# A change to a kernel

A Trainium2 kernel in raw Bass. Each change is traced through the code before it is run; then its result is given, and at the end why.

## The inputs

From the reference program:

~~~python
D_MODEL = 1024
BATCH = 1
SEQ = 512
DEPTH = 2
HEAD_DIM = 64
N_HEADS_A = 6
DILATED_PATTERNS = ((128, 1), (512, 4), (2048, 16))
N_HEADS_B = 6
Q_LORA_RANK = 384
KV_LORA_RANK = 256
QK_NOPE_DIM = 64
QK_ROPE_DIM = 32
V_HEAD_DIM = 64
ROPE_BASE = 10000.0
MLA_Q_BLOCK = 128
N_HEADS_C = 4
GRID_W = 64
NA_ROWS = 8
NA_COLS = 16
NA_COL_BLOCK = 16
NA_COL_SPAN = 32
WIDTH_A = N_HEADS_A * HEAD_DIM
WIDTH_B = N_HEADS_B * V_HEAD_DIM
WIDTH_C = N_HEADS_C * HEAD_DIM
MIX_WIDTH = WIDTH_A + WIDTH_B + WIDTH_C
SPLIT_SIZES = (WIDTH_A, WIDTH_A, WIDTH_A, Q_LORA_RANK, KV_LORA_RANK, QK_ROPE_DIM, WIDTH_C, WIDTH_C, WIDTH_C)
IN_COLS = sum(SPLIT_SIZES)
D_FF = 2816
N_EXPERTS = 8
TOP_K = 2
D_FF_EXPERT = 3584
MOE_BLOCK = 128
RMS_EPS = 1e-6
NEG_INF = -1e30
kernel_name = "hybrid_dilated_mla_neighbourhood_moe_encoder"
_drawn_inputs = setup_inputs
def setup_inputs(seed: int = 0) -> dict:
    key = jax.random.key(seed)
    ks = jax.random.split(key, 24)
    f32 = jnp.float32
    n_dense = (DEPTH + 1) // 2
    n_moe = DEPTH // 2
    res = (2 * DEPTH) ** -0.5
    def normal(k, shape, fan_in, gain=1.0):
        return jax.random.normal(k, shape, f32) * (gain * fan_in ** -0.5)
    def norm_gain(k, shape):
        return 1.0 + 0.02 * jax.random.normal(k, shape, f32)
    return {
        "x": jax.random.normal(ks[0], (BATCH, SEQ, D_MODEL), f32),
        "g_mix": norm_gain(ks[1], (DEPTH, D_MODEL)),
        "w_in": normal(ks[2], (DEPTH, D_MODEL, IN_COLS), D_MODEL),
        "g_q": norm_gain(ks[3], (DEPTH, Q_LORA_RANK)),
        "g_kv": norm_gain(ks[4], (DEPTH, KV_LORA_RANK)),
        "w_uq": normal(ks[5], (DEPTH, Q_LORA_RANK, N_HEADS_B * (QK_NOPE_DIM + QK_ROPE_DIM)), Q_LORA_RANK),
        "w_ukv": normal(ks[6], (DEPTH, KV_LORA_RANK, N_HEADS_B * (QK_NOPE_DIM + V_HEAD_DIM)), KV_LORA_RANK),
        "rpb": 0.1 * jax.random.normal(ks[7], (DEPTH, N_HEADS_C, 2 * NA_ROWS - 1, 2 * NA_COLS - 1), f32),
        "g_out_a": norm_gain(ks[8], (DEPTH, WIDTH_A)),
        "g_out_b": norm_gain(ks[9], (DEPTH, WIDTH_B)),
        "g_out_c": norm_gain(ks[10], (DEPTH, WIDTH_C)),
        "w_o": normal(ks[11], (DEPTH, MIX_WIDTH, D_MODEL), MIX_WIDTH, res),
        "g_ffn": norm_gain(ks[12], (DEPTH, D_MODEL)),
        "w1": normal(ks[13], (n_dense, D_MODEL, D_FF), D_MODEL),
        "w3": normal(ks[14], (n_dense, D_MODEL, D_FF), D_MODEL),
        "w2": normal(ks[15], (n_dense, D_FF, D_MODEL), D_FF, res),
        "w_router": normal(ks[16], (n_moe, D_MODEL, N_EXPERTS), D_MODEL),
        "e_w1": normal(ks[17], (n_moe, N_EXPERTS, D_MODEL, D_FF_EXPERT), D_MODEL),
        "e_w3": normal(ks[18], (n_moe, N_EXPERTS, D_MODEL, D_FF_EXPERT), D_MODEL),
        "e_w2": normal(ks[19], (n_moe, N_EXPERTS, D_FF_EXPERT, D_MODEL), D_FF_EXPERT, res),
        "g_final": norm_gain(ks[20], (D_MODEL,)),
    }
def setup_inputs(seed=0):
    import zlib
    import numpy as np
    out = dict(_drawn_inputs(seed))
    spreads = {}
    factors = {'g_q': 5.59,
     'g_kv': 3.313,
     'g_out_a': 4.992,
     'g_out_b': 4.04,
     'g_out_c': 5.026,
     'g_ffn': 3.173,
     'g_final': 2.965}
    for name, (base, spread) in spreads.items():
        noise = np.random.default_rng([zlib.crc32(name.encode()), seed]).standard_normal(out[name].shape)
        drawn = base * np.exp(spread * noise) if base else spread * noise
        out[name] = __import__('jax').numpy.asarray(drawn.astype(out[name].dtype))
    for name, factor in factors.items():
        out[name] = (out[name] * factor).astype(out[name].dtype)
    return out
~~~

## The kernel

This version passes the check below. Parts that the changes do not touch are left out, as marked.

~~~python
from contextlib import ExitStack
import concourse.bass as bass
from concourse import mybir
F32 = mybir.dt.float32
F32R = mybir.dt.float32r
U32 = mybir.dt.uint32
I32 = mybir.dt.int32
ALU = mybir.AluOpType
ACT = mybir.ActivationFunctionType
AX = mybir.AxisListType
P = 128
SEQ, D, LAYERS = 512, 1024, 2
NT = SEQ // P
ND = D // P
HD = 64
HA, HB, HC = 6, 6, 4
NH = HA + HB + HC
RQ, RKV, ROPE = 384, 256, 32
QKB = HD + ROPE
WA, WB, WC = HA * HD, HB * HD, HC * HD
IN_COLS = 3 * WA + RQ + RKV + ROPE + 3 * WC
COL_QA, COL_KA, COL_VA = 0, WA, 2 * WA
COL_B = 3 * WA
COL_QC = COL_B + RQ + RKV + ROPE
COL_KC, COL_VC = COL_QC + WC, COL_QC + 2 * WC
DB = RQ + RKV + ROPE
DFF = 2816
NE, DFE = 8, 3584
# ... lines 29 to 32 left out
UNIT = 2 * P
NU = (2 * SEQ) // UNIT + NE - 1
PADW = 128
RING = 6144
# ... lines 37 to 39 left out
T_SIN = T_COS + NT * HB * 16
T_DIST = T_SIN + NT * HB * 16
# ... lines 42 to 46 left out
T_E = T_UNIT + NU * NE
# ... lines 48 to 67 left out
CH = DFF // UNIT
SLOPES = [2.0 ** (-8.0 * (h + 1) / HA) for h in range(HA)]
QSCALE = {"A": HD ** -0.5, "B": QKB ** -0.5, "C": HD ** -0.5}
ROT = 6
LAST_BANKS = [(2, 3, 4, 5), (0, 1, 2, 3)]
def front_jobs():
# ... lines 74 to 76 left out
        j += [(("cb", t - 1, i), "AD"[i]) for i in range(2)] if t else []
    j += [(("v", t, i), "AD"[i]) for t in range(NT - 1) for i in range(2)]
    j += [(("cT", t, i), "D") for t in range(NT) for i in range(2)]
# ... lines 80 to 87 stand in the diff
        p, k = g // 8, g % 8
        if p + 1 < len(PAIRS) and g != 1:
            j += prep_at(p + 1, k)
# ... lines 91 to 102 left out
def prep_jobs(p):
    if PAIRS[p][0] == "B":
        return [(("qk", p, w, i), "Q") for i in range(2) for w in range(2)]
    return [(("qk", p, w), "Q") for w in (1, 0)]
def prep_at(p, k):
    js = prep_jobs(p)
    at = [1, 3, 5, 7] if len(js) == 4 else [1, 3]
    return [js[at.index(k)]] if k in at else []
HIGH_AT = {1: [(1, 0)], 2: [(1, 1)], 3: [(0, 0), (0, 1)]}
LOW_AT = {1: [(1, 0)], 2: [(1, 1)], 3: [(0, 0)], 4: [(0, 1)]}
def parts_at(p, k, table):
    if PAIRS[p][0] == "B":
        return [name[2:] for name, _ in prep_at(p, k)]
    return table.get(k, [])
def dense_jobs():
    j = [((m, f), "AD"[m == "u"]) for f in range(FT) for m in ("g", "u")]
    j += [(("d", i, t), "D") for i in range(2) for t in range(NT)]
    return j
# ... lines 121 to 137 left out
IN_PARTS = [(l,) + part for l in range(LAYERS)
            for part in [("b", k) for k in range(ND)] + [("v", j) for j in range(4)] + [("uq", 0), ("uq", 1)]
            + [("qk", p, w) for p in (0, 1, 2, 6, 7) for w in (1, 0)]]
def in_part(*name):
    return IN_PARTS.index(name) + 1
IN_HIGH_AT = {3: ("qk", 2, 1), 5: ("qk", 2, 0), 26: ("qk", 6, 1), 30: ("qk", 6, 0), 44: ("qk", 7, 1), 46: ("qk", 7, 0)}
IN_LOW_AT = {5: ("qk", 2, 1), 7: ("qk", 2, 0), 28: ("qk", 6, 1), 32: ("qk", 6, 0), 45: ("qk", 7, 1), 47: ("qk", 7, 0)}
OUT_HIGH_AT = {54: 0, 56: 1, 58: 2, 60: 3}
OUT_LOW_AT = {56: 0, 58: 1, 60: 2, 62: 3}
class Jobs:
# ... lines 148 to 162 left out
    def filled(self, *name):
        return self.at[name] + 1
    def emptied(self, *name):
        return self.nth[self.at[name]]
def trunk(nc, a):
    J = Jobs()
    ctx = ExitStack()
    with ctx:
        def sb(name, cols, dt=F32, rows=P):
            return ctx.enter_context(nc.sbuf_tensor(name, [rows, cols], dt))
        def sem(name):
            return ctx.enter_context(nc.semaphore(name))
# ... lines 175 to 180 left out
        ring = sb("weight_ring", 2 * RING)
# ... lines 182 to 193 left out
        qk = part(2 * 2 * 2 * SEQ)
# ... lines 195 to 197 left out
        soft = part(7 * SEQ)
# ... lines 199 to 276 left out
        ring_slots = [ring[:, SLOT * i:SLOT * (i + 1)] for i in range(3)]
# ... lines 278 to 283 left out
        yT = A0[:, at:at + ND * UNIT].rearrange("p (k s) -> p k s", k=ND)
        at += ND * UNIT
        eh = A0[:, at:at + EHS * UNIT].rearrange("p (f s) -> p f s", f=EHS)
        at += EHS * UNIT
        esil = A0[:, at:at + 2 * UNIT].rearrange("p (b s) -> p b s", b=2)
        at += 2 * UNIT
# ... lines 290 to 292 left out
        hot = A0[:, at - 2 * UNIT - EHS * UNIT:at - 2 * UNIT].rearrange("p (t s) -> p t s", t=NT)
        XT = hT[:, 0:ND * UNIT].rearrange("p (k s) -> p k s", k=ND)
        back = [v.rearrange("p (n d) -> p n d", n=NT) for v in (slot_at[0], slot_at[2])]
        gate_rows = hT[:, ND * UNIT:ND * UNIT + NT * UNIT].rearrange("p (t s) -> p t s", t=NT)
        gate_cols = hT[:, ND * UNIT + NT * UNIT:].rearrange("p (r s) -> p r s", r=2)
# ... lines 298 to 305 left out
        logit, top, lot0, lot1, both = (rt(NT, NE) for _ in range(5))
# ... lines 307 to 309 left out
        gap, eg, den, g0, g1 = (rt(NT) for _ in range(5))
        tile_cnt = rt(NT, NE)
        cnt, more, units, incl, excl, first, tot = (rt(NE) for _ in range(7))
        past, owns, left = rt(NU, NE), rt(NU, NE), rt(NU, NE)
        planf = rt(3 * NU + 2)
# ... lines 315 to 318 left out
        plan = rt(3 * NU + 2).bitcast(I32)
        slot = rt(NT * 2).bitcast(U32)
        wr = rt(ND * NE).rearrange("p (k e) -> p k e", k=ND)
        rows_dram = nc.dram_tensor("rows_by_slot", [(NU + 2) * UNIT, D], F32).ap()
        x_dram = nc.dram_tensor("rows_between_layers", [SEQ, D], F32).ap()
        y_dram = nc.dram_tensor("results_by_slot", [(NU + 1) * UNIT, D], F32).ap()
        pad_dram = nc.dram_tensor("padded_bias", [GRID, LAYERS * HC * 15, PADW], F32).ap()
        loaded = [sem("ring_loaded_0"), sem("ring_loaded_1")]
        tab_in, gains_in = sem("tables_loaded"), sem("gains_loaded")
# ... lines 328 to 333 stand in the diff
        filled = sem("banks_filled")
        heads_high = sem("high_parts_of_heads_made")
        emptied = {"A": sem("banks_emptied_by_act"), "D": sem("banks_emptied_by_dve"), "X": sem("exponentials_done"),
# ... lines 337 to 340 left out
        rope_ready = sem("rope_done")
# ... lines 342 to 353 left out
        filled_before, router_in = sem("rows_filled_before_scatter"), sem("router_loaded")
# ... lines 355 to 368 left out
        def wsrc(ap, c0, n):
            return ap[:, c0:c0 + n].rearrange("(k p) c -> p k c", p=P)
        def entry(key, loads, last):
            entries.append((key, loads, last))
        for l in range(LAYERS):
            w_in, w_uq, w_ukv, w_o = (a[n][l] for n in ("w_in", "w_uq", "w_ukv", "w_o"))
            entry((l, "b"), [(0, 8, DB, wsrc(w_in, COL_B, DB))], (l, "cb", NT - 1, 1))
            entry((l, "v"), [(0, 8, WA, wsrc(w_in, COL_VA, WA)), (8 * WA, 8, WC, wsrc(w_in, COL_VC, WC))],
                  (l, "v", NT - 1, 1))
            entry((l, "uq"), [(0, 3, HB * QKB, wsrc(w_uq, 0, HB * QKB)),
                              (3 * HB * QKB, 2, HB * P, wsrc(w_ukv, 0, HB * P))], (l, "kvn", NT - 1, 1))
            entry((l, "qkA"), [(0, 8, 2 * WA, wsrc(w_in, COL_QA, 2 * WA))], (l, "qk", 2, 0))
            entry((l, "qkC"), [(0, 8, 2 * WC, wsrc(w_in, COL_QC, 2 * WC))], (l, "qk", 7, 0))
            for i in range(2):
                entry((l, "o", i), [(0, 8, 512, wsrc(w_o, 512 * i, 512))], (l, "op", NT - 1, i))
# ... lines 384 to 396 left out
        full_at = []
# ... lines 398 to 400 left out
        def wview(key, i=0):
            n = n_of[key]
            o, k, c, _ = entries[n][1][i]
            s = (n % 2) * RING + o
            return ring[:, s:s + k * c].rearrange("p (k c) -> p k c", k=k)
        def in_words(view, l, key, j, w=0):
            if key == "qk":
                n = n_of[(l, key + PAIRS[j][0])]
                _, k, c, _ = entries[n][1][0]
# ... lines 410 to 412 left out
            n = n_of[(l, key)]
            s, size = {"b": (j * DB, DB), "v": (j * 2 * (WA + WC), 2 * (WA + WC)),
                       "uq": (j * 3 * HB * QKB, (3 * HB * QKB, 2 * HB * P)[j % 2])}[key]
            s += (n % 2) * RING
            return view[:, s:s + size]
        def in_high_words(key, j, w=0):
            if key == "qk":
                return qk_parts[j > 0][:, w * ND * P:(w + 1) * ND * P].rearrange("p (k c) -> p k c", k=ND)
            if key == "uq":
                return uq_high[j][:, :]
            n = {"b": DB, "v": 2 * (WA + WC)}[key]
            return (b_high if key == "b" else v_high)[:, j * n:(j + 1) * n]
        def in_operands(l, key, i):
            o, k, c, _ = entries[n_of[(l, key)]][1][i]
            high = {"b": b_high, "v": v_high, "uq": uq_high[i]}[key]
            h = 0 if key == "uq" else o
            s = (n_of[(l, key)] % 2) * RING + o
# ... lines 430 to 440 left out
        def parts_free(engine, kind, j):
            if kind == "w" and j >= WS:
                engine.wait_ge(filled, J.filled(0, "gu"[(j - WS) % 2], (j - WS) // 2))
            elif kind == "v" and j < VS:
                engine.wait_ge(filled, J.filled(0, "u", FT - 2 if j < 2 else FT - 1))
            elif kind == "v" and j - VS == FT - 1:
                engine.wait_ge(filled, J.filled(0, "d", 0, NT - 1))
            elif kind == "v":
                engine.wait_ge(w2_used, j - VS + 1 - (j - VS >= FT))
        @block.sync
# ... lines 451 to 456 stand in the diff
                if n >= 2:
                    last_use = entries[n - 2][2]
                    if last_use[0] == "split":
                        sp.wait_ge(low_made, split_of(*last_use[1:]) + 1)
                    else:
# ... lines 462 to 467 stand in the diff
                        .then_inc(loaded[n % 2], 16)
                if key[1:] == ("o", 1):
                    for t in range(NT):
                        src = x_dram if key[0] else a["x"][0]
                        sp.dma_start(x3[:, t, :], src[t * P:(t + 1) * P, :]).then_inc(x_back[t], 16)
                if n == 0:
                    for t in range(2, NT):
                        sp.dma_start(x3[:, t, :], a["x"][0, t * P:(t + 1) * P, :]).then_inc(x_in[t], 16)
                    sp.dma_start(tab[:, T_COS:], a["tables"][:, T_COS:]).then_inc(tab_in, 16)
            L = LAYERS - 1
            def load_part(e, p):
                c, m = divmod(p, 3)
                if m < 2:
                    src = a[("e_w1", "e_w3")[m]][0][e][:, c * FC * P:(c + 1) * FC * P].rearrange("(k p) c -> p k c", p=P)
                    sp.dma_start(gate_up[p % SLOTS], src).then_inc(slot_in[p % SLOTS], 16)
                else:
                    src = a["e_w2"][0][e][c * FC * P:(c + 1) * FC * P, :].rearrange("(f p) c -> p f c", p=P)
                    sp.dma_start(down[p % SLOTS], src).then_inc(slot_in[p % SLOTS], 16)
            def slot_used(u, p):
                c, m = divmod(p, 3)
                sp.wait_ge(dn_done if m == 2 else gu_filled, u * FE + (c * FC + FC + GIVEN_GU))
            sp.wait_ge(pv_done, LAYERS * STEPS)
            load_part(0, 0)
            assert n_of[(L, "o", 0)] % 2 == 1
            sp.wait_ge(filled, J.filled(L, "op", NT - 1, 0))
            load_part(0, 1)
            sp.wait_ge(filled, J.filled(L, "op", NT - 1, 1))
            for p in range(2, SLOTS):
                load_part(0, p)
            sp.wait_ge(plan_ready, 1)
            n_units = sp.value_load(plan[0:1, 2 * NU:2 * NU + 1], min_val=1, max_val=NU)
            sp.dma_start(y_dram[bass.ds(n_units * UNIT, UNIT), :], a["x"][0][0:UNIT, :]).then_inc(idle_set, 16)
            with sp.Fori(0, NU) as u:
                with sp.If(u < n_units):
                    e = sp.value_load(plan[0:1, bass.ds(u, 1)], min_val=0, max_val=NE - 1)
                    nxt = sp.value_load(plan[0:1, bass.ds(u + 2 * NU + 1, 1)], min_val=0, max_val=NE - 1)
# ... lines 504 to 506 left out
                    with sp.If(u + 1 < n_units):
# ... lines 508 to 510 left out
                    sp.sem_inc(idle_set, 16)
                with sp.Else():
                    sp.dma_start(y_dram[bass.ds(u * UNIT + UNIT, UNIT), :], a["x"][0][0:UNIT, :]).then_inc(idle_set, 16)
            for t in range(NT):
                sp.wait_ge(fin_ready, t + 1)
                sp.dma_start(a["out"][0][t * P:(t + 1) * P, :], x3[:, t, :]).then_inc(out_done, 16)
            sp.wait_ge(out_done, 16 * NT)
        @block.gpsimd
        def _(pool):
# ... lines 520 to 523 left out
            pool.wait_ge(loaded[n_of[(0, "v")] % 2], full_at[n_of[(0, "v")]])
# ... lines 525 to 532 left out
            for l in range(LAYERS):
                if l:
                    for i in range(2):
                        for t in range(NT):
                            at = slice(i * 512, (i + 1) * 512)
                            pool.wait_ge(emptied["D"], J.emptied(l - 1, "d", i, t))
                            pool.dma_start(x_dram[t * P:(t + 1) * P, at], x3[:, t, at]).then_inc(x_saved[t], 16)
                for n in range(HA + HC):
                    if n == 0:
                        pool.wait_ge(lat_ready, l * NT + NT)
                    if l or n >= 2:
                        m = l * (HA + HC) + n - 2
                        ll, mm = divmod(m, HA + HC)
                        last = (mm if mm < HA else mm + HB) * NT + NT - 1
                        pool.wait_ge(emptied["D"], J.emptied(ll, "S", last))
# ... lines 548 to 555 left out
                    else:
# ... lines 557 to 562 left out
                                           .rearrange("p (a c) -> p a c", a=14), src).then_inc(strip_in, 16)
                        pool.wait_ge(strip_in, 32 * (l * HC + h + 1))
                        b3 = buf.rearrange("p (a c) -> p a c", a=14)
# ... lines 566 to 576 stand in the diff
            pool.wait_ge(filled_before, 16 * ((NU + 1) * UNIT // SEQ))
            pool.wait_ge(h_ready, 2 * LAYERS * NT)
            pool.wait_ge(slots_ready, 1)
            for t in range(NT):
                for j in range(2):
                    pool.indirect_dma_start(rows_dram, bass.IndirectOffsetOnAxis(ap=slot[:, 2 * t + j:2 * t + j + 1], axis=0),
                                            h4[:, t, :], None).then_inc(scattered, 16)
            pool.wait_ge(plan_ready, 1)
            n_units = pool.value_load(plan[0:1, 2 * NU:2 * NU + 1], min_val=1, max_val=NU)
            pool.wait_ge(scattered, 16 * 2 * NT)
            with pool.Fori(0, NU) as u:
                with pool.If(u < n_units):
                    pool.wait_ge(turned, u * 8 + 4)
                    pool.dma_start(rows, rows_dram[bass.ds(u * UNIT + 2 * UNIT, UNIT), :]
# ... lines 591 to 596 left out
            pool.wait_ge(idle_set, NU * 16 + 32)
# ... lines 598 to 605 left out
        def _(pe):
            pe.wait_ge(ident_in, 16)
            def take(*name):
                n = J.at[name]
                if n >= ROT:
                    pe.wait_ge(emptied[J.who[n - ROT]], J.nth[n - ROT])
                return ps[:, n % ROT, :]
            def arrived(key):
                n = n_of[key]
                pe.wait_ge(loaded[n % 2], full_at[n])
            def emptied_upto(*name):
                pe.wait_ge(emptied[J.who[J.at[name]]], J.emptied(*name))
            def turn(job, srcs):
# ... lines 619 to 622 left out
                last.then_inc(filled, 1)
            def first_latents(l, rows_high, rows_low, w):
                b = [take(l, "cb", 0, 0)[:, 0:RQ], take(l, "cb", 0, 1)[:, 0:RKV + ROPE]]
                w_high, w_low = w
                for k in range(ND):
                    pe.wait_ge(in_low, in_part(l, "b", k))
                    for i, cols in enumerate((slice(0, RQ), slice(RQ, DB))):
# ... lines 630 to 632 left out
                        if k == ND - 1:
                            last.then_inc(filled, 1)
            def rows_times(job, rows_high, rows_low, w, kt, c0, n):
# ... lines 636 to 641 left out
                last.then_inc(filled, 1)
            def out_times(l, t, i):
# ... lines 644 to 651 left out
                last.then_inc(filled, 1)
            def cols_times(job, w_high, w_low, ks):
# ... lines 654 to 659 left out
                if ND - 1 in ks:
                    last.then_inc(filled, 1)
# ... lines 662 to 672 left out
            def prep(l, name, ks=range(ND)):
                p, w = name[1], name[2]
                kind, pp = PAIRS[p]
                if kind == "B":
                    h = 2 * pp + name[3]
                    src = kvn4 if w else qn4
                    turn((l,) + name, [src[:, t, h, 0:QKB] for t in range(NT)])
                    return
                pe.wait_ge(in_low, in_part(l, "qk", p, w))
                cols_times((l,) + name, in_high_words("qk", p, w), in_words(ring_low, l, "qk", p, w), ks)
            def logits(t):
# ... lines 684 to 688 left out
                last.then_inc(filled, 1)
            for l in range(LAYERS):
# ... lines 691 to 715 left out
                for t in range(NT):
# ... lines 717 to 719 left out
                    for i in range(2):
                        rows_times((l, "qn", t, i), ch3[:, 0:3, at], cl3[:, 0:3, at], in_operands(l, "uq", 0), 3,
                                   3 * QKB * i, 3 * QKB)
# ... lines 723 to 727 left out
                for name, _ in prep_jobs(0):
                    prep(l, name)
                def scores(g):
# ... lines 731 to 733 left out
                    if t == 0:
                        for name, _ in prep_jobs(p):
                            if kind != "B" or name[3] == i:
                                emptied_upto(l, *name)
                    b = take(l, "S", g)
                    if kind == "B":
                        at = slice(t * P, (t + 1) * P)
                        q, k = qkh[0:QKB, p % 2, 0, i, at], qkh[0:QKB, p % 2, 1, i, :]
                        nc.tensor.matmul(b[:, :], q, kl4[0:QKB, p % 2, i, :], start=True, stop=False)
                        nc.tensor.matmul(b[:, :], ql4[0:QKB, p % 2, i, at], k, start=False, stop=False)
                        nc.tensor.matmul(b[:, :], q, k, start=False, stop=True).then_inc(filled, 1)
                        return
                    q = qkh[:, p % 2, 0, i, t * P:(t + 1) * P]
# ... lines 747 to 755 stand in the diff
                    kind, pp = PAIRS[p]
                    emptied_upto(l, "PT", g)
# ... lines 758 to 760 left out
                    for k in range(NT):
                        if kind == "B":
                            v = kvn4[:, k, 2 * pp + i, HD:160]
# ... lines 764 to 769 left out
                for g in range(STEPS):
# ... lines 771 to 773 left out
                    if p + 1 < len(PAIRS) and PAIRS[p + 1][0] == "B":
                        for name, _ in prep_at(p + 1, g % 8):
                            pe.wait_ge(rope_ready, l + 1)
                            prep(l, name)
                    elif p + 1 < len(PAIRS):
                        for name, _ in prep_at(p + 1, g % 8 + 1) if g else ():
                            prep(l, name, range(0, ND // 2))
                        for name, _ in prep_at(p + 1, g % 8) if g != 1 else ():
                            prep(l, name, range(ND // 2, ND))
# ... lines 783 to 806 left out
                if l == 0:
                    for j in range(2 * FT):
# ... lines 809 to 816 left out
                        last.then_inc(filled, 1)
                    for i in range(2):
# ... lines 819 to 827 left out
                        for f in range(FT - behind):
                            parts_made(max(split_of("v", i * FT + f), split_of("h", f)))
                            for t in range(NT):
# ... lines 831 to 833 left out
                                if f == FT - 1:
                                    last.then_inc(filled, 1)
                                elif t == NT - 1:
                                    last.then_inc(w2_used, 1)
                        if behind:
                            parts_made(len(SPLITS) - 1)
                            for t in range(NT):
                                for f in range(FT - behind, FT):
                                    last = product(f, t)
                                last.then_inc(filled, 1)
# ... lines 844 to 850 left out
            last.then_inc(filled, 1)
# ... lines 852 to 855 left out
            nc.tensor.matmul(b[:, P:P + NT * NE], ones, every, start=True, stop=True).then_inc(filled, 1)
            pe.wait_ge(emptied["D"], J.emptied(l, "rk"))
# ... lines 858 to 938 left out
            with nc.body("units_done", valid_engines=only_pe):
# ... lines 940 to 947 left out
                for half in range(2):
                    pe.wait_ge(turn_out, n_units * 8 + (4 + 2 * half + 2 + GIVEN_TURN))
# ... lines 950 to 979 left out
        def _(act):
            def bank(*name):
                act.wait_ge(filled, J.filled(*name))
                return ps[:, J.bank(*name), :]
# ... lines 984 to 991 left out
            def square(src, col, scratch=hr[:, 1, :]):
# ... lines 993 to 996 left out
                nc.scalar.activation(scratch[:, 0:n], src, ACT.Square, scale=n ** -0.5,
# ... lines 998 to 1002 left out
            def x_root(t, *scratch):
                square(x3[:, t, :], t, *scratch)
                own_root(t, t + 1)
            def group(l, i):
                c0, c1 = GROUPS[i]
                act.wait_ge(o_out, l * NH + c1 // HD)
# ... lines 1009 to 1014 left out
            def high_of_head(l, p, w, i):
                own = slice(i * HD, (i + 1) * HD)
                if PAIRS[p][0] == "B":
                    b = bank(l, "qk", p, w, i)
                    last = nc.scalar.copy(qkh[0:QKB, p % 2, w, i, :], b[0:QKB, :])
                elif w == 0:
                    b = bank(l, "qk", p, w)
                    last = nc.scalar.mul(qkh[own, p % 2, 0, i, :], b[own, :], QSCALE[PAIRS[p][0]])
                else:
                    b = bank(l, "qk", p, w)
                    for to in (slice(0, HD), slice(HD, P)):
                        last = nc.scalar.copy(qkh[to, p % 2, 1, i, :], b[own, :])
                last.then_inc(heads_high, 1)
# ... lines 1028 to 1038 stand in the diff
                    turned_high_parts(l, "hT", t)
                if t == 0:
                    for k in range(ND):
# ... lines 1042 to 1045 left out
                        in_high_part(l, "b", k)
                    if l:
                        turned_high_parts(l, "hT", 1)
                if t in (2, 3):
                    in_high_part(l, "v", 2 * t - 4)
                    in_high_part(l, "v", 2 * t - 3)
                if t:
                    copy_out(cn[:, t - 1, 0:RQ], (l, "cb", t - 1, 0), RQ)
            def out_high_part(l, i, j):
                n = n_of[(l, "o", i)]
                act.wait_ge(loaded[n % 2], full_at[n])
                if i == 0:
                    act.wait_ge(pv_done, l * STEPS + (HA + HB) * NT)
                nc.scalar.copy(o_high[i][j], out_words(ring, l, i, j)).then_inc(out_high, 1)
# ... lines 1060 to 1083 left out
            def expo(l, g):
                h, t = divmod(g, NT)
                act.wait_ge(nmax_ready, l * STEPS + g + 1)
                if l * STEPS + g >= 3:
                    ll, gg = divmod(l * STEPS + g - 3, STEPS)
                    act.wait_ge(filled, J.filled(ll, "PT", gg))
                if t == 0 and l * NH + h >= 2:
                    act.wait_ge(o_out, l * NH + h - 1)
                src = ps[:, J.bank(l, "S", g), :] if PAIRS[h // 2][0] == "B" else sc[:, g % 2, :]
                nc.scalar.activation(pr[:, g % 3, :], src, ACT.Exp, bias=nmx[:, g % 4:g % 4 + 1],
                                     accum_out=ls[:, h % 2, t:t + 1]).then_inc(emptied["X"], 1)
            for l in range(LAYERS):
                for t in range(NT):
                    if l:
                        act.wait_ge(emptied["D"], J.emptied(l - 1, "d", 1, t))
# ... lines 1099 to 1108 left out
                for t in range(NT - 1):
                    copy_out(vac3[:, t, 0:WA], (l, "v", t, 0), WA)
                    if t == 0:
                        in_high_part(l, "uq", 0)
                        in_high_part(l, "uq", 1)
                for t in range(NT):
# ... lines 1115 to 1133 stand in the diff
                        b = bank(l, "PT", g)
                        if l * STEPS + g >= 2:
                            act.wait_ge(pv_done, l * STEPS + g - 1)
# ... lines 1137 to 1141 left out
                    if g in (HA * NT + 4, (HA + HB) * NT + 4):
                        group(l, 0 if g < (HA + HB) * NT else 1)
                    if g in IN_HIGH_AT:
                        in_high_part(l, *IN_HIGH_AT[g])
# ... lines 1146 to 1156 left out
                for t in range(NT):
                    act.wait_ge(emptied["D"], J.emptied(l, "op", t, 1))
# ... lines 1159 to 1164 left out
                if l == 0:
                    for f in range(FT):
# ... lines 1167 to 1171 left out
                        if f >= 2:
                            act.wait_ge(emptied["D"], J.emptied(l, "u", f - 2))
# ... lines 1174 to 1182 left out
            n_units = act.value_load(plan[0:1, 2 * NU:2 * NU + 1], min_val=1, max_val=NU)
# ... lines 1184 to 1199 left out
            with act.Fori(0, NU) as u:
                with act.If(u < n_units):
                    for f in range(FE):
                        act.wait_ge(gu_filled, u * FE + (f + 1 + GIVEN_GU))
                        act.wait_ge(gu_free, u * FE + (f - 1 + GIVEN_FREE))
                        nc.scalar.activation(esil[:, f % 2, :], ps[:, f % 2, 0:UNIT], ACT.Silu).then_inc(e_silu, 1)
# ... lines 1206 to 1218 left out
        def _(dve):
            links = [0]
            def link(ins):
                links[0] += 1
                ins.then_inc(dve_link, 1)
                dve.wait_ge(dve_link, links[0])
            def bank(*name):
                dve.wait_ge(filled, J.filled(*name))
                return ps[:, J.bank(*name), :]
            def copy_out(dst, job, n=512):
                nc.vector.tensor_copy(dst, bank(*job)[:, 0:n]).then_inc(emptied["D"], 1)
# ... lines 1230 to 1296 left out
            def low_of_head(l, p, w, i):
                highs[0] += 1
                dve.wait_ge(heads_high, highs[0])
                own, other = slice(i * HD, (i + 1) * HD), slice((1 - i) * HD, (2 - i) * HD)
                if PAIRS[p][0] == "B":
                    b = bank(l, "qk", p, w, i)
                    low = (kl4 if w else ql4)[0:QKB, p % 2, i, :]
                    nc.vector.tensor_tensor(low, b[0:QKB, :], qkh[0:QKB, p % 2, w, i, :], ALU.subtract)\
                        .then_inc(emptied["Q"], 1)
                    return
                b = bank(l, "qk", p, w)
                high = qkh[own, p % 2, w, i, :]
                if w == 0:
                    last = nc.vector.scalar_tensor_tensor(out=qkh[other, p % 2, 0, i, :], in0=b[own, :],
                                                          scalar=QSCALE[PAIRS[p][0]], in1=high,
                                                          op0=ALU.mult, op1=ALU.subtract)
                else:
                    for to in (slice(0, HD), slice(HD, P)):
                        last = nc.vector.tensor_tensor(kl4[to, p % 2, i, :], b[own, :], high, ALU.subtract)
                if i:
                    last.then_inc(emptied["Q"], 1)
# ... lines 1318 to 1325 stand in the diff
                kind = PAIRS[h // 2][0]
                b = bank(l, "S", g)
                if l * STEPS + g >= 4:
# ... lines 1329 to 1332 left out
                else:
                    n = h if kind == "A" else h - HB
# ... lines 1335 to 1341 left out
                    dve.wait_ge(emptied["D"], J.emptied(l, "S", g))
                nc.vector.tensor_scalar(nmx[:, g % 4:g % 4 + 1], m, -1.0, None, ALU.mult).then_inc(nmax_ready, 1)
            def head_out(l, h):
# ... lines 1345 to 1347 left out
                link(nc.vector.reciprocal(rl[:, h % 2, :], ls[:, h % 2, :]))
                dve.wait_ge(pv_done, l * STEPS + NT * h + NT)
                c = ROPE if kind == "B" else HD * i
# ... lines 1351 to 1366 stand in the diff
            def low_part(kind, j):
                if (kind, j) not in SPLITS:
# ... lines 1369 to 1371 left out
                if kind == "h":
                    dve.wait_ge(emptied["D"], J.emptied(0, "u", j))
                    src, dst = hid[:, j, :], hl3[j]
                else:
# ... lines 1376 to 1382 left out
                    dve.wait_ge(loaded[e % 2], full_at[e])
# ... lines 1384 to 1390 left out
                if kind == "h" and j:
                    dve.wait_ge(filled, J.filled(0, "u", FT - 1))
# ... lines 1393 to 1404 left out
                    nc.vector.tensor_tensor(low, b, high[:, ks, at], ALU.subtract).then_inc(emptied["D"], 1)
            def in_low_part(l, key, j, w=0):
                dve.wait_ge(in_high, in_part(*((l, key, j, w) if key == "qk" else (l, key, j))))
                nc.vector.tensor_tensor(in_words(ring_low, l, key, j, w), in_words(ring, l, key, j, w),
                                        in_high_words(key, j, w), ALU.subtract).then_inc(in_low, 1)
            def out_low_part(l, i, j):
                dve.wait_ge(out_high, out_part(l, i, j))
                nc.vector.tensor_tensor(out_words(ring_low, l, i, j), out_words(ring, l, i, j), o_high[i][j],
# ... lines 1413 to 1428 left out
            for l in range(LAYERS):
                def latent(t):
                    copy_out(cn[:, t, RQ:DB], (l, "cb", t, 1), RKV + ROPE)
# ... lines 1432 to 1439 left out
                dve.wait_ge(emptied["A"], J.emptied(l, "cb", NT - 1, 0))
                dve.wait_ge(emptied["D"], J.emptied(l, "cb", NT - 1, 1))
# ... lines 1442 to 1454 left out
                for t in range(1, NT - 1):
                    copy_out(vac3[:, t, WA:WA + WC], (l, "v", t, 1), WC)
# ... lines 1457 to 1463 stand in the diff
                for w in (1, 0):
                    in_low_part(l, "qk", 0, w)
                for t in range(NT):
                    for i in range(2):
                        b = bank(l, "kvn", t, i)[:, 0:3 * P].rearrange("p (h w c) -> p h w c", h=3, w=2)
                        kv = kvn4[:, t, 3 * i:3 * i + 3, :]
                        nc.vector.tensor_copy(kv[:, :, 0:HD], b[:, :, 0, :])
# ... lines 1471 to 1489 stand in the diff
                    if g % 2 == 1:
                        b = bank(l, "PT", g)
                        if l * STEPS + g >= 2:
                            dve.wait_ge(pv_done, l * STEPS + g - 1)
                        nc.vector.tensor_copy(pt[:, 1, :], b).then_inc(emptied["D"], 1)
                    if g % NT == 2 and g > 2:
                        head_out(l, g // NT - 1)
                    if g // 8 + 1 < len(PAIRS):
                        prep_low(l, g // 8 + 1, [g % 8])
# ... lines 1499 to 1524 left out
                if l == 0:
                    nc.vector.memset(small[:, 255:256], 0.0).then_inc(gains_free, 1)
                    for f in range(FT):
# ... lines 1528 to 1532 left out
                        dve.wait_ge(emptied["A"], J.emptied(l, "g", f))
# ... lines 1534 to 1544 left out
            dve.wait_ge(emptied["D"], J.emptied(l, "lt"))
# ... lines 1546 to 1564 left out
            V.tensor_copy(tile_cnt, b[:, P:P + NT * NE].rearrange("p (t e) -> p t e", t=NT)).then_inc(emptied["D"], 1)
            dve.wait_ge(emptied["D"], J.emptied(l, "rk"))
# ... lines 1567 to 1586 left out
            V.tensor_scalar(slot, slotf.rearrange("p t j -> p (t j)"), float(UNIT), None, ALU.add).then_inc(slots_ready, 1)
# ... lines 1588 to 1606 left out
            dve.wait_ge(emptied["D"], J.emptied(l, "rk"))
# ... lines 1608 to 1625 left out
            with dve.Fori(0, NU) as u:
                with dve.If(u < n_units):
                    for f in range(FE):
                        dve.wait_ge(e_silu, u * FE + (f + 1))
                        dve.wait_ge(dn_done, u * FE + (f - EHS + 1 + GIVEN_GU))
                        tt(eh[:, f % EHS, :], ps[:, f % 2, UNIT:2 * UNIT], esil[:, f % 2, :], ALU.mult).then_inc(gu_free, 1)
# ... lines 1632 to 1641 left out
            def last_sum(half, t):
                dve.wait_ge(last_summed, NT * half + t + 1)
# ... lines 1644 to 1695 left out
~~~

## The check

Each version is built for the chip and then run in the instruction-level simulator with its race detector on. The run must end, and the outputs must be finite and agree with the reference within bounds. A version can fail by a data race, a semaphore race, a deadlock, NaN or inf, wrong values, a read of memory that it has not written, or a refusal by the build. The simulator fills memory that was never written with NaN and refuses most reads of bytes that still belong to an earlier tile. The race detector takes semaphore waits and drains, with what follows from them, as order. Queue order serves between TensorE's matmuls and transposes, except in the row-tile case below; on another engine it does not order a compute instruction's write after an earlier compute instruction's read, whatever the distance. It also counts as data races, when nothing orders them, two engines on one PSUM bank and 32-partition quadrant, reads included; two matmuls from different row tiles of one tiling mode into one bank and quadrant; and two Pool instructions in which different Q7 cores both read or both write the same 16 partitions, the cores being counted from each operand's start partition. A wait on an engine's compute instruction covers its earlier compute instructions. Most reads of SBUF or PSUM bytes last written under another tensor's name are refused, padding included.

## Change 1, to the kernel above

~~~diff
--- before.py
+++ after.py
@@ -80,8 +80,8 @@
     j += [(("v", NT - 1, i), "AD"[i]) for i in range(2)]
     j += [(("qn", t, i), "A") for t in range(NT) for i in range(2)]
     j += [(("kvn", t, i), "D") for t in range(NT) for i in range(2)]
-    j += prep_jobs(0) + prep_at(1, 1)
-    j += [(("S", 0), "D"), (("S", 1), "D")]
+    j += prep_jobs(0)
+    j += [(("S", 0), "D"), (("S", 1), "D")] + prep_at(1, 1)
     for g in range(STEPS):
         if g + 2 < STEPS:
             j.append((("S", g + 2), "X" if PAIRS[(g + 2) // 8][0] == "B" else "D"))
@@ -328,6 +328,7 @@
         x_in = [sem(f"x_loaded_{t}") for t in range(NT)]
         x_saved, x_back = ([sem(f"x_{what}_{t}") for t in range(NT)] for what in ("saved", "reloaded"))
         in_high, in_low = sem("high_parts_of_w_in_made"), sem("low_parts_of_w_in_made")
+        first_in = sem("first_half_of_latent_weights_loaded")
         ident_in, mix_in = sem("identity_loaded"), sem("first_gain_loaded")
         act_link = sem("act_order")
         rpb_in, pad_set, pad_out = sem("position_bias_loaded"), sem("pad_set"), sem("pad_stored")
@@ -451,6 +452,9 @@
         def _(sp):
             sp.dma_start(x3[:, 0, :], a["x"][0, 0:P, :]).then_inc(x_in[0], 16)
             sp.dma_start(tab[:, 0:T_COS], a["tables"][:, 0:T_COS]).then_inc(ident_in, 16)
+            half = ND // 2 * P
+            sp.dma_start(ring[:, 0:ND // 2 * DB].rearrange("p (k c) -> p k c", k=ND // 2),
+                         wsrc(a["w_in"][0][0:half, :], COL_B, DB)).then_inc(first_in, 16)
             sp.dma_start(g_mix, a["g_mix"][0].partition_broadcast(P)).then_inc(mix_in, 16)
             sp.dma_start(x3[:, 1, :], a["x"][0, P:2 * P, :]).then_inc(x_in[1], 16)
             for n, (key, loads, last) in enumerate(entries):
@@ -462,6 +466,8 @@
                         sp.wait_ge(filled, J.filled(*last_use))
                 if key[1:] == ("o", 1):
                     sp.wait_ge(pv_done, key[0] * STEPS + STEPS - 6)
+                if n == 0:
+                    loads = [(half // P * DB, ND // 2, DB, wsrc(a["w_in"][0][half:, :], COL_B, DB))]
                 for (o, k, c, src) in loads:
                     s = (n % 2) * RING + o
                     sp.dma_start(ring[:, s:s + k * c].rearrange("p (k c) -> p k c", k=k), src)\
@@ -566,11 +572,12 @@
                         cm = tab[:, T_CMASK:T_CMASK + GRID].unsqueeze(1).to_broadcast([P, 14, GRID])
                         nc.gpsimd.tensor_tensor(b3, b3, cm, ALU.add).then_inc(strip_ready, 1)
                 if l == 0:
-                    for i in range((NU + 1) * UNIT // SEQ):
-                        pool.dma_start(rows_dram[UNIT + i * SEQ:UNIT + (i + 1) * SEQ, :], a["x"][0]).then_inc(filled_before, 16)
                     pool.wait_ge(gains_free, 1)
                     for dst, src in layer_gains(1):
                         pool.dma_start(dst, src.partition_broadcast(P)).then_inc(gains_in, 16)
+                    pool.wait_ge(filled, J.filled(0, "g", 2))
+                    for i in range((NU + 1) * UNIT // SEQ):
+                        pool.dma_start(rows_dram[UNIT + i * SEQ:UNIT + (i + 1) * SEQ, :], a["x"][0]).then_inc(filled_before, 16)
             pool.wait_ge(y_ready, LAYERS * NT)
             pool.dma_start(wr, a["w_router"][0].rearrange("(k p) e -> p k e", p=P)).then_inc(router_in, 16)
             pool.dma_start(g_mix, a["g_final"].partition_broadcast(P)).then_inc(final_gain, 16)
@@ -747,9 +754,11 @@
                     nc.tensor.matmul(b[:, :], q, kl4[:, p % 2, i, :], start=True, stop=False)
                     nc.tensor.matmul(b[:, :], q, qkh[:, p % 2, 1, i, :], start=False, stop=True).then_inc(filled, 1)
                 for name, _ in prep_at(1, 1):
-                    prep(l, name)
+                    prep(l, name, range(0, ND // 2))
                 scores(0)
                 scores(1)
+                for name, _ in prep_at(1, 1):
+                    prep(l, name, range(ND // 2, ND))
                 def weigh(g):
                     h, t = divmod(g, NT)
                     p, i = divmod(h, 2)
@@ -1028,11 +1037,13 @@
             def prep_high(l, p, ks):
                 for k in ks:
                     for w, i in parts_at(p, k, HIGH_AT):
-                        if (p, w) != (1, 1):
-                            high_of_head(l, p, w, i)
+                        high_of_head(l, p, w, i)
             def in_high_part(l, key, j, w=0):
                 n = n_of[(l, key + (PAIRS[j][0] if key == "qk" else ""))]
-                act.wait_ge(loaded[n % 2], full_at[n])
+                if (l, key) == (0, "b") and j < ND // 2:
+                    act.wait_ge(first_in, 16)
+                else:
+                    act.wait_ge(loaded[n % 2], full_at[n])
                 nc.scalar.copy(in_high_words(key, j, w), in_words(ring, l, key, j, w)).then_inc(in_high, 1)
             def first_norm_turned(l, t):
                 if 2 <= t < NT:
@@ -1115,19 +1126,17 @@
                     turned_high_parts(l, "cT", t)
                 copy_out(vac3[:, NT - 1, 0:WA], (l, "v", NT - 1, 0), WA)
                 act.wait_ge(emptied["D"], J.emptied(l, "cT", 0, 0))
-                for w in (1, 0):
-                    in_high_part(l, "qk", 0, w)
                 for t in range(NT):
                     for i in range(2):
                         b = bank(l, "qn", t, i)
                         nc.scalar.mul(qn4[:, t, 3 * i:3 * i + 3, :], b[:, 0:3 * QKB], QSCALE["B"])\
                             .then_inc(emptied["A"], 1)
                 for w in (1, 0):
+                    in_high_part(l, "qk", 0, w)
+                for w in (1, 0):
                     in_high_part(l, "qk", 1, w)
                 prep_high(l, 0, range(8))
                 expo(l, 0)
-                for i in range(2):
-                    high_of_head(l, 1, 1, i)
                 expo(l, 1)
                 for g in range(STEPS):
                     if g % 2 == 0:
@@ -1318,8 +1327,7 @@
             def prep_low(l, p, ks):
                 for k in ks:
                     for w, i in parts_at(p, k, LOW_AT):
-                        if (p, w) != (1, 1):
-                            low_of_head(l, p, w, i)
+                        low_of_head(l, p, w, i)
             highs = [0]
             def row_max(l, g):
                 h, t = divmod(g, NT)
@@ -1351,16 +1359,13 @@
                 o = ps[:, ROT + h % 2, :].rearrange("p (t c) -> p t c", t=NT)[:, :, c:c + HD]
                 r = rl[:, h % 2, :].unsqueeze(2).to_broadcast([P, NT, HD])
                 nc.vector.tensor_tensor(on[:, :, h * HD:(h + 1) * HD], o, r, ALU.mult).then_inc(o_out, 1)
-            def rotate(x1, x2, cos, sin, n):
-                w = [sc_flat[:, i * 384:i * 384 + n * 16].rearrange("p (n c) -> p n c", c=16) for i in range(2)]
-                w += [st_flat[:, i * 384:i * 384 + n * 16].rearrange("p (n c) -> p n c", c=16) for i in range(2)]
+            def rotate(x1, x2, cos, sin, n, scratch):
+                w = [scratch[:, i * 384:i * 384 + n * 16].rearrange("p (n c) -> p n c", c=16) for i in range(4)]
                 for dst, s, f in ((w[0], x1, cos), (w[1], x2, sin), (w[2], x1, sin), (w[3], x2, cos)):
                     last = nc.vector.tensor_tensor(dst, s, f, ALU.mult)
                 link(last)
                 nc.vector.tensor_tensor(x1, w[0], w[1], ALU.subtract)
                 return nc.vector.tensor_tensor(x2, w[2], w[3], ALU.add)
-            sc_flat = soft[:, 5 * SEQ:7 * SEQ]
-            st_flat = soft[:, 3 * SEQ:5 * SEQ]
             def add_to_x(l, job, t, i):
                 xs = x3[:, t, 512 * i:512 * i + 512]
                 nc.vector.tensor_tensor(xs, bank(l, *job), xs, ALU.add).then_inc(emptied["D"], 1)
@@ -1457,7 +1462,7 @@
                 kr = cn[:, :, RQ + RKV:DB]
                 cosk = tab[:, T_COS:T_SIN].rearrange("p (t h c) -> p t h c", t=NT, h=HB)[:, :, 0, :]
                 sink = tab[:, T_SIN:T_DIST].rearrange("p (t h c) -> p t h c", t=NT, h=HB)[:, :, 0, :]
-                link(rotate(kr[:, :, 0:16], kr[:, :, 16:32], cosk, sink, NT))
+                link(rotate(kr[:, :, 0:16], kr[:, :, 16:32], cosk, sink, NT, soft[:, 3 * SEQ:7 * SEQ]))
                 for t in range(NT):
                     turned_low_parts(l, "cT", t)
                 copy_out(vac3[:, NT - 1, WA:WA + WC], (l, "v", NT - 1, 1), WC)
@@ -1471,19 +1476,18 @@
                         nc.vector.tensor_copy(kv[:, :, QKB:160], b[:, :, 1, :]).then_inc(emptied["D"], 1)
                 for w in (1, 0):
                     in_low_part(l, "qk", 1, w)
-                prep_low(l, 0, range(8))
                 for t in range(NT):
                     nc.vector.tensor_copy(kvn4[:, t, :, HD:QKB], kr[:, t, :].unsqueeze(1).to_broadcast([P, HB, ROPE]))
                 dve.wait_ge(emptied["A"], J.emptied(l, "qn", NT - 1, 1))
                 q3 = qn.rearrange("p (n c) -> p n c", c=QKB)
                 cosq = tab[:, T_COS:T_SIN].rearrange("p (n c) -> p n c", c=16)
                 sinq = tab[:, T_SIN:T_DIST].rearrange("p (n c) -> p n c", c=16)
-                rotate(q3[:, :, HD:HD + 16], q3[:, :, HD + 16:QKB], cosq, sinq, NT * HB).then_inc(rope_ready, 1)
+                rotate(q3[:, :, HD:HD + 16], q3[:, :, HD + 16:QKB], cosq, sinq, NT * HB, soft[:, 0:3 * SEQ])\
+                    .then_inc(rope_ready, 1)
+                prep_low(l, 0, range(8))
                 dve.wait_ge(rope_ready, l + 1)
                 row_max(l, 0)
                 row_max(l, 1)
-                for i in range(2):
-                    low_of_head(l, 1, 1, i)
                 for g in range(STEPS):
                     if g + 2 < STEPS:
                         row_max(l, g + 2)
~~~

### Trace

1. The hunks in order.
 - Job list: `prep_at(1, 1)`, the job `("qk",1,1)`, moves from before `("S",0)` to after `("S",1)`. This shifts bank numbers and `filled` counts.
 - New semaphore `first_in`, and an SP load of `ring[:, 0:4*DB]`. The n == 0 load becomes the second half only.
 - Pool: the `rows_dram` fill moves after the gains loads, behind `filled` for `("g",2)`.
 - PE: `prep` of `qk 1 1` is split into ks 0..3 before the two scores and ks 4..7 after.
 - ACT: `prep_high` loses its `(1, 1)` exception, `in_high_part` gets the `first_in` wait, `in_high_part qk 0` moves after the `qn` copies, and the two explicit `high_of_head(l, 1, 1, i)` go.
 - DVE: the same exception goes from `prep_low`, `rotate` takes a scratch (`soft[:, 3*SEQ:7*SEQ]` or `soft[:, 0:3*SEQ]`), `prep_low(l, 0, ...)` moves after the query rotation, and the two explicit `low_of_head(l, 1, 1, i)` go.

2. Half load of the latent weights. Row chunks k = 0..3 fill columns 0..4*DB, and the second load starts at offset `half // P * DB` = 4*DB, so the two are disjoint and complete. The replaced list has one load, as the entry had, so `loaded[0]` still gets one 16 for it. ACT waits `first_in` 16 for j < 4 and `loaded` for j >= 4. DVE reads the ring words after `in_high`, which follows those waits. Closed.

3. Pool fill. Could the wait on `filled` for `("g",2)` block something PE needs to reach it? The wait sits at the end of the l == 0 pass, after all its strips. PE's first gate products need parts from ACT and DVE and weights from SP, none of which the printed lines tie to `filled_before`. The consumer waits `filled_before` with the same total as before. Closed on the printed lines.

4. Rotation scratch. Four pieces of 384 columns make 1536 = 3*SEQ, so the query rotation fits in `soft[:, 0:3*SEQ]`; the key rotation uses 1536 of 2048. The exact names over `soft` are left out. If `soft[:, 0:3*SEQ]` is `pr`, its next writer is ACT `expo(l, 0)`, which waits `nmax_ready`, incremented by DVE after `dve.wait_ge(rope_ready, l + 1)`. In layer 1 the earlier readers of `pr` on PE precede `pv_done`, which `head_out` awaits. Only the last of the rotation's instructions carries `rope_ready`, and a wait on it covers the earlier ones. Closed.

5. ACT's reordering of `in_high_part qk 0` after the `qn` copies. DVE's `in_low_part(l, "qk", 0, w)` now waits longer. The `qn` copies need PE's `qn` products, whose `cT` predecessors DVE has emptied before that point, so there is no cycle here. The `in_high` order stays qk 0 1, qk 0 0, qk 1 1, qk 1 0, as `IN_PARTS` has it.

6. `filled` counts. PE issues S0, S1, then the second half of `qk 1 1`, whose `last.then_inc` fires only with `ND - 1 in ks`. That matches the new list. The `heads_high` order on ACT and on DVE is (1,0), (1,1), (0,0), (0,1) for pair 0, then the same for pair 1. Both match.

7. Bank rotation around the moved job. Let K be the index of the last `kvn` job. Then `qk 0 1` = K+1, `qk 0 0` = K+2, S0 = K+3, S1 = K+4, `qk 1 1` = K+5. The loop appends `S(g+2)`, then `prep_at` except at g = 1; the `PT` line itself is left out, but PT g is a job of step g. So S2 = K+6, PT0 = K+7, S3 = K+8, PT1 = K+9, S4 = K+10, PT2 = K+11.
 `take` waits when n >= ROT: `pe.wait_ge(emptied[J.who[n - ROT]], J.nth[n - ROT])` with ROT = 6. For PT2 this is job K+5, `qk 1 1`, emptied by "Q". The early take of `qk 1 1` itself needs K-1, a `kvn` bank, and passes.

8. When is `qk 1 1` emptied now? For a pair not of kind B, as here, `emptied["Q"]` rises in `low_of_head` only `if i:`, so it takes (w, i) = (1, 1). `LOW_AT = {1: [(1, 0)], 2: [(1, 1)], ...}` with `prep_low(l, g // 8 + 1, [g % 8])` puts that at DVE step g = 2. There DVE has `row_max(4)`, which needs S4 = K+10, filled before PT2. DVE then stops at `dve.wait_ge(heads_high, highs[0])` until ACT has made the high part of (1, 1).

9. When does ACT make it? `HIGH_AT = {1: [(1, 0)], 2: [(1, 1)], ...}` puts it at k = 2. The loop's own call of `prep_high` is in the omitted lines; the loop body opens, however, with `if g % 2 == 0:` and `b = bank(l, "PT", g)`. At g = 2 this is `act.wait_ge(filled, J.filled(l, "PT", 2))`, ahead of anything else of that step. The only calls before the loop are `prep_high(l, 0, range(8))`, `expo(l, 0)` and `expo(l, 1)`, none of which touches pair 1. At ACT step 1 only (1, 0) is due, if the call uses the step's own k as DVE's does.

10. Do the three waits close a cycle? PE at PT2 waits `emptied["Q"]` for `qk 1 1`. DVE at g = 2 would give it, but waits `heads_high` for (1, 1). ACT at g = 2 would give that, but first waits PT2 on `filled`. PE is in order, so no later job can satisfy ACT. Could a different place of PT in the list save it? If PT g lagged one step, S5 would be the job six after `qk 1 1` and still come before PT2, so PE would stop there likewise.

11. Was this cycle absent before? Earlier, `qk 1 1` stood at K+3 and was emptied through the explicit `high_of_head` and `low_of_head` calls before the loop. Later pairs are unaffected: `qk 2 1` is job m at g = 9, then PT9 m+1, S12 m+2, PT10 m+3, S13 m+4, PT11 m+5, S14 m+6. Its emptying at step 10 depends on PT10 only, three places on, so no cycle arises. Only pair 1, filled ahead of step 0 yet emptied at step 2, is six places behind.

12. Weighing. The load split, pool order, scratch and counts close. The bank cycle at layer 0, step 2 holds on every schedule, provided ACT's hidden `prep_high` call follows the PT copy with index g % 8, which the tables and DVE's call support. Forecast: PE, ACT and DVE stop waiting on one another.

Verdict before the run: it deadlocks (chance of passing: 9 in 100).

### Result

The version deadlocked.

~~~text
DeadlockException: Deadlock detected!
simulate(): machine quiescent with 46 timeline(s) still parked — deadlock:
  core 0 I-1382: parked on SemWait { wait: SyncWait { sync_type: semaphore, id: 130, ant_name: Some("head_parts_split"), wait_mode: sem_ge_imm, wait_value: Some(3), wait_reg: None }, receive_overhead_ns: 29 }
  core 0 I-20879: parked on SemWait { wait: SyncWait { sync_type: semaphore, id: 125, ant_name: Some("banks_filled"), wait_mode: sem_ge_imm, wait_value: Some(59), wait_reg: None }, receive_overhead_ns: 4 }
  core 0 I-22904: parked on SemWait { wait: SyncWait { sync_type: semaphore, id: 126, ant_name: Some("high_parts_of_heads_made"), w
~~~

## Trying a fix

Step 10 found this: `head_parts_split` >= 3 is PE's wait for `qk 1 1`, the third "Q" job; `banks_filled` >= 59 is likely ACT's for PT2; `high_parts_of_heads_made` is DVE's, its value cut off. Both halves of (w=1) must be handled at step 1, before PT2.

~~~diff
--- before.py
+++ after.py
@@ -109,6 +109,6 @@
     at = [1, 3, 5, 7] if len(js) == 4 else [1, 3]
     return [js[at.index(k)]] if k in at else []
-HIGH_AT = {1: [(1, 0)], 2: [(1, 1)], 3: [(0, 0), (0, 1)]}
-LOW_AT = {1: [(1, 0)], 2: [(1, 1)], 3: [(0, 0)], 4: [(0, 1)]}
+HIGH_AT = {1: [(1, 0), (1, 1)], 3: [(0, 0), (0, 1)]}
+LOW_AT = {1: [(1, 0), (1, 1)], 3: [(0, 0)], 4: [(0, 1)]}
 def parts_at(p, k, table):
     if PAIRS[p][0] == "B":
~~~

At step 1 neither ACT nor DVE needs PT2, so `qk 1 1` is emptied before PE needs its bank. Part order and semaphore totals stay. Later pairs already read this filled bank at step 1, and the two heads lie in different quadrants. The left-out ACT call could still be indexed or placed differently, and the deadlock may have hidden a race over the rotation scratch. Passing is likely. Chance of passing: 85 in 100.

The patched version passed the check.

The run confirms that making and emptying both parts of `qk 1 1` at step 1 breaks the circle; the patched version was not run on a chip. It cures the fault. "must be handled at step 1" is false: ACT may make both high parts at any point after pair 0's high parts and before its wait for PT2, step 0 included. DVE's `LOW_AT` need not change for this circle: once ACT makes (1, 1) at step 1, DVE can empty it at step 2, where `row_max` needs S4, filled before PT2. That ACT is free at step 1 was a guess at left-out lines. Pairs 2, 6 and 7 needlessly lose the spread of these parts over steps 1 and 2.

## Why change 1 failed

The rule that decides the case is the code's: in-order engines must not wait on semaphores in a circle, and `take` with `ROT = 6` ties each job to the emptying of the job six places earlier. Before the change, explicit `high_of_head` and `low_of_head` calls ahead of the loop freed the bank. A chip would hang as well, since the Trainium skill's page on debugging hangs lists unsatisfiable semaphore waits as a cause (not run).

The trace in hindsight. The forecast was right, and by the real cause. Steps 7 to 10 decided it; PT2's place and the ACT call rested on left-out lines. The repair, which changes only the steps that `parts_at` gives, supports the call.

Step 11 is false in "S13 m+4, PT11 m+5, S14 m+6": `prep_at(2, 3)` puts `qk 2 0` at m+5, so PT11 is m+6. PT11 itself then waits for `qk 2 1`, but in the failing version its emptying still needs only PT10, at m+3, so no cycle arises there.

Step 4 is false in "the key rotation uses 1536 of 2048": n = `NT` = 4 gives 64 columns in each of four pieces, 256 in all, reaching column 1216.

Step 9 is false in "The only calls before the loop": ACT also calls `in_high_part(l, "qk", 1, w)` there. That makes high parts of pair 1's weights, not the head parts that DVE awaits, so the conclusion stands.

The patched version keeps the load split, Pool order and scratch, which settles those doubts for the simulator.

To carry over. When a job moves in a rotating bank list, find the job `ROT` places later and check that the moved bank can be emptied without any engine on the way, the one that makes what the emptying engine awaits included, first waiting for that later job or for one behind it.
